# A change to a kernel

A Trainium2 kernel in Tile. Each change is traced through the code before it is run; then its result is given, and at the end why.

## The inputs

From the reference program:

~~~python
D_MODEL = 1024
BATCH = 1
SEQ = 2048
DEPTH = 1
N_META = 16
CHUNK = 64
N_PAD = CHUNK - N_META
DN_HEADS = 4
DN_DK = 128
DN_DV = 128
CONV_K = 4
GLA_HEADS = 4
GLA_DK = 64
GLA_DV = 128
GLA_RANK = 16
GLA_NORMALIZER = 16.0
D_FF = 4 * D_MODEL
EPS = 1e-6
DN_QK = DN_HEADS * DN_DK
DN_V = DN_HEADS * DN_DV
GLA_QK = GLA_HEADS * GLA_DK
GLA_V = GLA_HEADS * GLA_DV
MIX_WIDTH = DN_V + GLA_V
SPLITS = (DN_QK, DN_QK, DN_V, DN_V, DN_HEADS, DN_HEADS, GLA_QK, GLA_QK, GLA_V, GLA_V, GLA_RANK)
IN_WIDTH = DN_QK * 2 + DN_V * 2 + DN_HEADS * 2 + GLA_QK * 2 + GLA_V * 2 + GLA_RANK
kernel_name = "hymba_gdn_gla_hybrid"
_drawn_inputs = setup_inputs
def setup_inputs(seed: int = 0) -> dict:
    key = jax.random.key(seed)
    ks = jax.random.split(key, 20)
    f32 = jnp.float32
    x = jax.random.normal(ks[0], (BATCH, SEQ, D_MODEL), f32)
    meta_tokens = jax.random.normal(ks[1], (N_META, D_MODEL), f32)
    norm1_g = 1.0 + 0.02 * jax.random.normal(ks[2], (DEPTH, D_MODEL), f32)
    w_in = jax.random.normal(ks[3], (DEPTH, D_MODEL, IN_WIDTH), f32) * D_MODEL ** -0.5
    conv_w = jax.random.normal(ks[4], (DEPTH, CONV_K, 2 * DN_QK + DN_V), f32) * CONV_K ** -0.5
    a_log = jnp.log(jax.random.uniform(ks[5], (DEPTH, DN_HEADS), f32, 1.0, 16.0))
    dt = jnp.exp(jax.random.uniform(ks[6], (DEPTH, DN_HEADS), f32, math_log(0.001), math_log(0.1)))
    dt_bias = dt + jnp.log(-jnp.expm1(-dt))
    dn_norm_g = 1.0 + 0.02 * jax.random.normal(ks[7], (DEPTH, DN_DV), f32)
    gla_w2 = jax.random.normal(ks[8], (DEPTH, GLA_RANK, GLA_QK), f32) * GLA_RANK ** -0.5
    gla_b = 0.01 * jax.random.normal(ks[9], (DEPTH, GLA_QK), f32)
    gla_norm_g = 1.0 + 0.02 * jax.random.normal(ks[10], (DEPTH, GLA_DV), f32)
    w_out = jax.random.normal(ks[11], (DEPTH, MIX_WIDTH, D_MODEL), f32) * MIX_WIDTH ** -0.5
    norm2_g = 1.0 + 0.02 * jax.random.normal(ks[12], (DEPTH, D_MODEL), f32)
    w_up = jax.random.normal(ks[13], (DEPTH, D_MODEL, D_FF), f32) * D_MODEL ** -0.5
    w_down = jax.random.normal(ks[14], (DEPTH, D_FF, D_MODEL), f32) * D_FF ** -0.5
    final_norm_g = 1.0 + 0.02 * jax.random.normal(ks[15], (D_MODEL,), f32)
    return {"x": x, "meta_tokens": meta_tokens, "norm1_g": norm1_g, "w_in": w_in, "conv_w": conv_w,
            "a_log": a_log, "dt_bias": dt_bias, "dn_norm_g": dn_norm_g, "gla_w2": gla_w2, "gla_b": gla_b,
            "gla_norm_g": gla_norm_g, "w_out": w_out, "norm2_g": norm2_g, "w_up": w_up, "w_down": w_down,
            "final_norm_g": final_norm_g}
def setup_inputs(seed=0):
    import zlib
    import numpy as np
    out = dict(_drawn_inputs(seed))
    spreads = {}
    factors = {'dn_norm_g': 7.003,
     'gla_b': 8.0,
     'gla_norm_g': 6.291,
     'norm2_g': 3.431,
     'final_norm_g': 2.85}
    for name, (base, spread) in spreads.items():
        noise = np.random.default_rng([zlib.crc32(name.encode()), seed]).standard_normal(out[name].shape)
        drawn = base * np.exp(spread * noise) if base else spread * noise
        out[name] = __import__('jax').numpy.asarray(drawn.astype(out[name].dtype))
    for name, factor in factors.items():
        out[name] = (out[name] * factor).astype(out[name].dtype)
    return out
~~~

## The kernel

This version passes the check below. Parts that the changes do not touch are left out, as marked.

~~~python
from contextlib import ExitStack
import numpy as np
import concourse.bass as bass
import concourse.tile as tile
from concourse import mybir
from concourse._compat import with_exitstack
F32 = mybir.dt.float32
F32R = mybir.dt.float32r
I32 = mybir.dt.int32
AF = mybir.ActivationFunctionType
ALU = mybir.AluOpType
PSUM = bass.MemoryType.PSUM
DRAM = bass.MemoryType.DRAM
D = 1024
SEQ = 2048
NMETA = 16
EPS = 1e-6
TB = 512
NB = SEQ // TB
C = 128
NCH = SEQ // C
NK = D // 128
NTOK = 390
NEG = -1.0e30
HP = 300
SH = 2.0**-24
# ... lines 27 to 33 left out
@with_exitstack
def hybrid_kernel(ctx: ExitStack, tc: tile.TileContext, I: dict, out: bass.AP):
    nc = tc.nc
    V, A, G, T = nc.vector, nc.scalar, nc.gpsimd, nc.tensor
    cp = ctx.enter_context(tc.tile_pool(name="const", bufs=1))
    dp = ctx.enter_context(tc.tile_pool(name="scratch", bufs=1, space=DRAM))
    mmp = ctx.enter_context(tc.tile_pool(name="mmp", bufs=4, space=PSUM))
    wp = ctx.enter_context(tc.tile_pool(name="wts", bufs=2))
    wstack = ctx.enter_context(ExitStack())
    wk = wstack.enter_context(tc.tile_pool(name="work", bufs=2))
    def const(name, shape, src=None, dt=F32):
        t = cp.tile(shape, dt, name=name)
        if src is not None:
            nc.sync.dma_start(out=t, in_=src)
        return t
    ident = const("ident", [128, 128])
    ones = const("ones", [128, 128])
    G.memset(ones, 1.0)
    def mm(name):
        return mmp.tile([128, 512], F32, name=name, tag="mm")
    def h4(t):
        return t.rearrange("p (h c) -> p h c", h=4)
    def t512(name):
        return wk.tile([128, 512], F32, name=name, tag="t512", bufs=4)
    def k4(name, q=wk):
        return q.tile([128, D], F32, name=name, tag="k4", bufs=4)
    def av(name, dt=F32, q=wk):
        return q.tile([128, TB + 4], dt, name=name, tag="av", bufs=8)
    def act(name, q=wk):
        hi = q.tile([128, TB], F32R, name=f"{name}h", tag="ah", bufs=8)
        lo = q.tile([128, TB], F32R, name=f"{name}l", tag="al", bufs=8)
        return hi, lo
    def rsqrt(pool, name, ss, p, n, scale, eps, r=None):
        u = pool.tile([128, n], F32, name=f"{name}_u", tag=f"rsu{n}")
        V.tensor_scalar(out=u[:p], in0=ss, scalar1=scale, scalar2=eps, op0=ALU.mult, op1=ALU.add)
        if r is None:
            r = pool.tile([128, n], F32, name=f"{name}_r", tag=f"rsr{n}")
        G.tensor_tensor(out=r[:p], in0=u[:p], in1=mhalf[:p, 0:n], op=ALU.pow)
        return r
    mhalf = const("mhalf", [128, 16])
    G.memset(mhalf, -0.5)
    def wchunk(src, n, q=wp, eng=V):
        raw = wp.tile([128, 2, 512], F32, name="wraw", tag="wr", bufs=3)
        nc.sync.dma_start(out=raw[:, :, 0:n], in_=src)
        hi = q.tile([128, 2, 512], F32R, name="whi", tag="wh")
        lo = q.tile([128, 2, 512], F32R, name="wlo", tag="wl")
        with tc.high_priority(offset=HP):
            A.copy(out=hi[:, :, 0:n], in_=raw[:, :, 0:n])
            eng.tensor_tensor(
                out=lo[:, :, 0:n], in0=raw[:, :, 0:n], in1=hi[:, :, 0:n].bitcast(F32), op=ALU.subtract
            )
        return raw, hi, lo
    def split(src, hi, lo, scale=None):
        if scale is None:
            A.copy(out=hi, in_=src)
            V.tensor_tensor(out=lo, in0=src, in1=hi.bitcast(F32), op=ALU.subtract)
        else:
            A.activation(out=hi, in_=src, func=AF.Copy, scale=scale)
            V.scalar_tensor_tensor(out=lo, in0=src, scalar=scale, in1=hi.bitcast(F32), op0=ALU.mult, op1=ALU.subtract)
    def mm3(o, a, b, first, last):
        (ah, al), (bh, bl) = a, b
        T.matmul(o, lhsT=ah, rhs=bh, start=first, stop=False)
        T.matmul(o, lhsT=ah, rhs=bl, start=False, stop=False)
        T.matmul(o, lhsT=al, rhs=bh, start=False, stop=last)
    qkv_d = [dp.tile([128, 12, TB], F32, name=f"qkv_d{b}") for b in range(NB)]
    gv_d = [dp.tile([4, 128, 512], F32, name=f"gv_d{b}") for b in range(NB)]
    gate_d = [dp.tile([4, 128, 1024], F32, name=f"gate_d{b}") for b in range(NB)]
    gla_d = [dp.tile([128, 6, TB], F32, name=f"gla_d{b}") for b in range(NB)]
    gcr_d = [dp.tile([16, 128], F32, name=f"gcr_d{b}") for b in range(NB)]
    gcm_d = dp.tile([4, NMETA], F32, name="gcm_d")
    mix_d = [dp.tile([128, 8, TB], F32, name=f"mix_d{b}") for b in range(NB)]
    xs_d = [dp.tile([128, NK, TB], F32, name=f"xs_d{i}") for i in range(2)]
    sq_d = [dp.tile([128, 16, TB], F32, name=f"sq_d{i}") for i in range(7)]
    scan = ctx.enter_context(ExitStack())
    bps = scan.enter_context(tc.tile_pool(name="bps", bufs=4, space=PSUM))
    bp = scan.enter_context(tc.tile_pool(name="scan", bufs=1))
    def ps(name):
        return bps.tile([128, 512], F32, name=name, tag="ps")
    tri = bp.tile([128, 128], F32, name="tri")
    madd = bp.tile([128, 128], F32, name="madd")
    mint = bp.tile([128, 128], I32, name="mint")
    beta = [bp.tile([128, 4, 4], F32, name=f"beta{b}") for b in range(NB)]
    gct = [bp.tile([128, 4, 4], F32, name=f"gct{b}") for b in range(NB)]
    beta_m = bp.tile([NMETA, 1, 4], F32, name="beta_m")
    gct_m = bp.tile([NMETA, 1, 4], F32, name="gct_m")
    S = bp.tile([128, 4, 128], F32, name="S")
    Sg = bp.tile([128, 4, 128], F32, name="Sg")
    G.memset(Sg, 0.0)
    kqv_m = bp.tile([128, 12, NMETA], F32, name="kqv_m")
    gla_m = bp.tile([128, 4, NMETA], F32, name="gla_m")
    gv_m = bp.tile([NMETA, 512], F32, name="gv_m")
    def phase_a(b, kc, late=None):
        convw, tails, g1, ealog, dtb, w2, gb, rmask = kc
        meta = b == 0
        def log1p(e, p, shape, tag):
            q = t512("l1p") if shape == [512] else wk.tile([128] + shape, F32, name="l1p", tag=tag)
            V.tensor_scalar(out=q[:p], in0=e, scalar1=LOG1P[-1], scalar2=None, op0=ALU.mult)
            for ck in LOG1P[-2::-1]:
                yield False
                V.scalar_tensor_tensor(out=q[:p], in0=q[:p], scalar=ck, in1=e, op0=ALU.add, op1=ALU.mult)
            return q
        hT = {}
        def normless(k):
            if k not in hT:
                xk = t512("xk")
                nc.sync.dma_start(out=xk, in_=I["xT"][b, k])
                hT[k] = act("h")
                split(xk, *hT[k], g1[:, k : k + 1])
            return hT[k]
        rt = wk.tile([128, 4], F32, name="rt", tag="rt")
        rb = wk.tile([128, 512], F32, name="rb", tag="rb", bufs=1)
        if meta:
            hm = wk.tile([128, NK, 32], F32, name="hm", tag="hm", bufs=1)
# ... lines 147 to 151 left out
            eq = wk.tile([128, 2, NMETA], F32, name="eq", tag="eq", bufs=1)
        def stats():
            if late is not None:
                late(0)
            ss = wk.tile([128, 4], F32, name="ss", tag="ss")
            for t in range(4):
                xt = k4("xt")
                r0 = b * TB + t * 128
                nc.sync.dma_start(out=xt, in_=I["x"][r0 : r0 + 128, :])
                A.activation(out=xt, in_=xt, func=AF.Square, accum_out=ss[:, t : t + 1])
            rsqrt(wk, "n1", ss, 128, 4, 1.0 / D, EPS, rt)
            pb = mm("rstd_bc")
            for t in range(4):
                dg = wk.tile([128, 128], F32, name="dg", tag="dg")
                G.tensor_scalar(out=dg, in0=ident, scalar1=rt[:, t : t + 1], scalar2=None, op0=ALU.mult)
                T.matmul(pb[:, t * 128 : (t + 1) * 128], lhsT=ones, rhs=dg, start=True, stop=True)
            A.copy(out=rb, in_=pb)
            if meta:
                xm = k4("xm")
                G.memset(xm, 0.0)
                for q in range(4):
                    nc.sync.dma_start(out=xm[32 * q : 32 * q + NMETA, :], in_=I["meta"])
                ssm = wk.tile([128, 1], F32, name="ssm", tag="ssm", bufs=1)
                A.activation(out=xm, in_=xm, func=AF.Square, accum_out=ssm)
                rm = rsqrt(wk, "n1m", ssm, 128, 1, 1.0 / D, EPS)
                for half in range(2):
                    c0 = 64 * half
                    V.tensor_tensor(
                        out=eq[:, half, :], in0=ident[:, c0 : c0 + NMETA], in1=ident[:, c0 + 32 : c0 + 32 + NMETA], op=ALU.add
                    )
                V.tensor_scalar(out=eq, in0=eq, scalar1=rm, scalar2=None, op0=ALU.mult)
        stages = []
        def step(between):
            for job in list(stages):
                if between or not job[1]:
                    job[1] = next(job[0], None)
                    if job[1] is None:
                        stages.remove(job)
        def group(src, n, chan, evac, on_done, meta_n=0, on_meta=None, mid=None):
            banks = [mm("pa") for _ in range(4)]
            pm = ps("pmeta") if meta_n else None
            mh = meta_n // 2
            for kk in range(4):
                raw, wh, wl = wchunk(src[kk], n, eng=G if kk in (1, 2) else V)
                for j in range(4):
                    for k2 in range(2):
                        k = 2 * kk + k2
                        js = slice(j * 128, (j + 1) * 128)
                        h = normless(k)
                        w = (wh[:, k2, 0:n], wl[:, k2, 0:n])
                        if chan:
                            mm3(banks[j], [x[:, js] for x in w], h, k == 0, k == NK - 1)
                        else:
                            mm3(banks[j][:, 0:n], [x[:, js] for x in h], w, k == 0, k == NK - 1)
                step(False)
                for q in range(4 if meta_n else 0):
                    half, k2 = divmod(q, 2)
                    T.matmul(
                        pm[32 * q : 32 * q + 32, 0:mh],
                        lhsT=hm[:, 2 * kk + k2, :],
                        rhs=raw[:, k2, half * mh : (half + 1) * mh],
                        start=kk == 0,
                        stop=kk == 3,
                    )
            if mid is not None:
                mid()
            if meta_n:
                sb = k4("msb")
                V.tensor_copy(out=sb[:, 0:mh], in_=pm[:, 0:mh])
                po = ps("pmeta2")
                if chan:
                    for j in range(4):
                        c0 = j % 2 * 128
                        T.matmul(
                            po[:, j * NMETA : (j + 1) * NMETA], lhsT=sb[:, c0 : c0 + 128], rhs=eq[:, j // 2, :], start=True, stop=True
                        )
                else:
                    for half in range(2):
                        T.matmul(po[0:NMETA, half * mh : (half + 1) * mh], lhsT=eq[:, half, :], rhs=sb[:, 0:mh], start=True, stop=True)
                on_meta(po)
            st = [evac(j, banks[j]) for j in range(4)]
            step(True)
            for j in range(4):
                on_done(j, st[j])
        def scalars(sm, p, nt, bt, gc, gcr):
            w = [128, nt, 4]
            def tl(name):
                return wk.tile(w, F32, name=name, tag="sm4", bufs=8)
# ... lines 240 to 258 left out
            row = wk.tile([16, 128], F32, name="gcrow", tag="gcrow", bufs=1)
            V.tensor_copy(out=row[0:n, 0:p], in_=pr[0:n, 0:p])
            nc.sync.dma_start(out=gcr, in_=row[0:n, 0:p])
        def gla_decay(sm, p, nt, dst, done=None):
# ... lines 263 to 269 left out
            for j in range(2):
# ... lines 271 to 278 left out
                l = yield from log1p(e[:, 0:n], 128, [512] if n == 512 else [n], f"l1p_{n}")
                V.scalar_tensor_tensor(out=x[:, 0:n], in0=x[:, 0:n], scalar=0.0, in1=l[:, 0:n], op0=ALU.min, op1=ALU.subtract)
                V.tensor_tensor_scan(out=dst[j], data0=rmask[:, 0:n], data1=x[:, 0:n], initial=0.0, op0=ALU.mult, op1=ALU.add)
            if done is not None:
                done()
        sm = wk.tile([128, 4, 24], F32, name="sm", tag="sm")
        def evac_tok(t, pt):
            st = av("tok")
            A.activation(out=st[:, 0:NTOK], in_=pt[:, 0:NTOK], func=AF.Copy, scale=rt[:, t : t + 1])
            return st
        def gate_piece(y, t, c0, n):
            th = t512("gth")
            A.activation(out=th[:, 0:n], in_=y, func=AF.Tanh, scale=0.5)
            V.scalar_tensor_tensor(out=th[:, 0:n], in0=th[:, 0:n], scalar=1.0, in1=y, op0=ALU.add, op1=ALU.mult)
            nc.sync.dma_start(out=gate_d[b][t][:, c0 : c0 + n], in_=th[:, 0:n])
        def done_t0(t, st):
            V.tensor_copy(out=sm[:, t, :], in_=st[:, 0:24])
            nc.sync.dma_start(out=gv_d[b][t][:, 0:366], in_=st[:, 24:NTOK])
        def decays():
            bb = k4("bb").rearrange("p (j c) -> p j c", j=2)
            jobs = [
                scalars(sm, 128, 4, beta[b], gct[b], gcr_d[b]),
                gla_decay(sm, 128, 4, [bb[:, 0, :], bb[:, 1, :]], lambda: nc.sync.dma_start(out=gla_d[b][:, 4:6, :], in_=bb)),
            ]
            if meta:
                jobs.append(scalars(smm, NMETA, 1, beta_m, gct_m, gcm_d))
                jobs.append(gla_decay(smm, NMETA, 1, [gla_m[:, 2, :], gla_m[:, 3, :]]))
            stages.extend([g, next(g)] for g in jobs)
        def done_t1(t, st):
            nc.sync.dma_start(out=gv_d[b][t][:, 366:512], in_=st[:, 0:146])
            gate_piece(st[:, 146:NTOK], t, 0, 244)
        def meta_t0(pm):
            V.tensor_copy(out=smm[:NMETA, 0, :], in_=pm[:NMETA, 0:24])
            V.tensor_copy(out=gv_m[:, 0:366], in_=pm[:NMETA, 24:390])
        def meta_t1(pm):
            V.tensor_copy(out=gv_m[:, 366:512], in_=pm[:NMETA, 0:146])
        def evac_g(j, pt):
            st = av("gqk")
            V.scalar_tensor_tensor(out=st[:, 0:TB], in0=pt, scalar=0.125 if j < 2 else 1.0, in1=rb, op0=ALU.mult, op1=ALU.mult)
            return st
        def done_g(j, st):
            nc.sync.dma_start(out=gla_d[b][:, j, :], in_=st[:, 0:TB])
        def meta_g(pm):
            V.tensor_copy(out=gla_m[:, 0:2, :], in_=pm[:, 2 * NMETA : 4 * NMETA].rearrange("p (a b) -> p a b", a=2))
        def conv_group(i):
            def meta_c(pm):
# ... lines 325 to 328 left out
                y = wk.tile([128, 4, NMETA], F32, name="ym", tag="ym")
                z = wk.tile([128, 4, NMETA], F32, name="zm", tag="zm")
# ... lines 331 to 344 left out
            def evac_c(j, pt):
                raw = av("craw")
                V.tensor_tensor(out=raw[:, 3 : TB + 3], in0=pt, in1=rb, op=ALU.mult)
                return raw
            def done_c(j, raw):
                m = 4 * i + j
                V.tensor_copy(out=raw[:, 0:3], in_=tails[:, m, :])
                V.tensor_copy(out=tails[:, m, :], in_=raw[:, TB : TB + 3])
                y = t512("cy")
                A.activation(out=y, in_=raw[:, 0:TB], func=AF.Copy, scale=convw[:, m, 0:1])
                for q in range(1, 4):
                    V.scalar_tensor_tensor(
                        out=y, in0=raw[:, q : q + TB], scalar=convw[:, m, q : q + 1], in1=y, op0=ALU.mult, op1=ALU.add
                    )
                th = t512("cth")
                A.activation(out=th, in_=y, func=AF.Tanh, scale=0.5)
                V.scalar_tensor_tensor(out=y, in0=th, scalar=1.0, in1=y, op0=ALU.add, op1=ALU.mult)
                nc.sync.dma_start(out=qkv_d[b][:, m, :], in_=y)
            group(I["wch"][i], 512, True, evac_c, done_c, 512 if meta else 0, meta_c)
        if meta:
            smm = wk.tile([128, 1, 24], F32, name="smm", tag="smm", bufs=1)
            raw_m = wk.tile([128, 12, NMETA + 3], F32, name="raw_m", tag="raw_m", bufs=1)
            G.memset(raw_m, 0.0)
        group(I["wtk"][0], NTOK, False, evac_tok, done_t0, NTOK if meta else 0, meta_t0, stats)
        if late is not None:
            late(1)
        decays()
        for i in range(3):
            conv_group(i)
        if late is not None:
            late(2)
        group(I["wch"][3], 512, True, evac_g, done_g, 512 if meta else 0, meta_g)
        group(I["wtk"][1], NTOK, False, evac_tok, done_t1, 146 if meta else 0, meta_t1)
        group(I["wtk"][2], NTOK, False, evac_tok, lambda t, st: gate_piece(st[:, 0:NTOK], t, 244, NTOK))
        group(I["wtk"][3], NTOK, False, evac_tok, lambda t, st: gate_piece(st[:, 0:NTOK], t, 634, NTOK))
        assert not stages
    def b2k(name, tag, bufs, dt=F32):
        return bp.tile([128, 4, 128], dt, name=name, tag=tag, bufs=bufs)
    ATs = [bp.tile([128, 4, 128], F32, name=f"AT{i}") for i in range(1)]
    V4s = [bp.tile([128, 4, 128], F32, name=f"V4{i}") for i in range(2)]
    for t in ATs + V4s:
        G.memset(t, 0.0)
    def bc4(a, n, p=128):
        return a.unsqueeze(2).broadcast_to([p, 4, n])
    def dn_pre(c):
        p = C if c is not None else NMETA
        r = {}
        gcb = b2k("gcb", "gcb", 2)
        if c is not None:
            b, t = divmod(c, 4)
            kqv = bp.tile([128, 12, 128], F32, name="kqv", tag="kqv", bufs=2)
# ... lines 396 to 405 left out
        ss = bp.tile([128, 8], F32, name="ss8", tag="ss8", bufs=2)
# ... lines 407 to 409 left out
        n8 = 4
        if c is not None:
            n8 = 8
            pq = ps("pq")
# ... lines 414 to 419 left out
        nkh = bp.tile([128, 4], F32, name="nkh", tag="nkh", bufs=2)
        V.tensor_scalar(out=nkh[:p], in0=ss[:p, 0:4], scalar1=0.5, scalar2=2 * EPS, op0=ALU.mult, op1=ALU.add)
        V.tensor_tensor(out=nkh[:p], in0=nkh[:p], in1=rk[:p, 0:4], op=ALU.mult)
        brk2 = bp.tile([128, 4], F32, name="brk2", tag="brk2", bufs=3)
        V.tensor_tensor(out=brk2[:p], in0=rk[:p, 0:4], in1=rk[:p, 0:4], op=ALU.mult)
        V.tensor_tensor(out=brk2[:p], in0=brk2[:p], in1=bt[:p], op=ALU.mult)
        nbrk2 = bp.tile([128, 4], F32, name="nbrk2", tag="nbrk2", bufs=2)
        V.tensor_scalar(out=nbrk2[:p], in0=brk2[:p], scalar1=-1.0, scalar2=None, op0=ALU.mult)
        if c is not None:
            rq = bp.tile([128, 4], F32, name="rq", tag="rq", bufs=3)
            V.tensor_scalar(out=rq, in0=rk[:, 4:8], scalar1=float(128**-0.5), scalar2=None, op0=ALU.mult)
            r["rq"] = rq
        ngc = bp.tile([128, 4], F32, name="ngc", tag="ngc", bufs=2)
        V.tensor_scalar(out=ngc[:p], in0=gc[:p], scalar1=-1.0, scalar2=None, op0=ALU.mult)
        egd = bp.tile([128, 4], F32, name="egd", tag="egd", bufs=2)
        V.tensor_tensor(out=egd[:p], in0=gcb[:p, :, p - 1], in1=ngc[:p], op=ALU.add)
        A.activation(out=egd[:p], in_=egd[:p], func=AF.Exp)
        kdt = b2k("kdt", "kdt", 2)
        V.tensor_tensor(out=kdt[:p], in0=h4(pk)[:p], in1=bc4(egd[:p], 128, p), op=ALU.mult)
# ... lines 439 to 442 left out
        V.tensor_tensor(out=nkv[:p], in0=h4(pv)[:p], in1=bc4(nkh[:p], 128, p), op=ALU.mult)
# ... lines 444 to 452 left out
        U = b2k("U", "U", 2)
        for h in range(4):
            V.scalar_tensor_tensor(
                out=U[:p, h, 0:p], in0=h4(pkk)[:p, h, 0:p], scalar=nbrk2[:p, h : h + 1], in1=gm[:p, h, 0:p], op0=ALU.mult, op1=ALU.mult
            )
        if c is not None:
            pqk = ps("pqk")
            for h in range(4):
# ... lines 461 to 466 left out
    def dn_inverse(rs, vts):
        meta = rs[0]["c"] is None
        nq = 1 if meta else 4
        w = NMETA if meta else 32
        L = 4 * nq * len(rs)
        name = "m" if meta else str(rs[0]["c"])
        d1 = dp.tile([L, w, w], F32, name=f"inv_u{name}")
        d2 = dp.tile([L, w, w], F32, name=f"inv_v{name}")
# ... lines 475 to 479 left out
        v = bp.tile([32, 1024], F32, name="inv_v", tag="inv_v", bufs=1)
        tm = bp.tile([32, 256], F32, name="inv_t", tag="inv_t", bufs=1)
# ... lines 482 to 539 left out
    def post(po, scale, gate, mix):
        sq = b2k("sq", "tmp", 6)
        ms = bp.tile([128, 4], F32, name="ms", tag="ms", bufs=2)
        for h in range(4):
            A.activation(out=sq[:, h, :], in_=h4(po)[:, h, :], func=AF.Square, accum_out=ms[:, h : h + 1])
        if scale is not None:
            V.tensor_tensor(out=ms, in0=ms, in1=scale, op=ALU.mult)
            V.tensor_tensor(out=ms, in0=ms, in1=scale, op=ALU.mult)
        f = rsqrt(bp, "f", ms, 128, 4, 1.0 / 128, EPS)
        if scale is not None:
            V.tensor_tensor(out=f, in0=f, in1=scale, op=ALU.mult)
        for h in range(4):
# ... lines 552 to 554 left out
    def dn_rec(r, gate, mix, first):
# ... lines 556 to 558 left out
        A.activation(out=egc[:, :, 0:p], in_=gcb[:, :, 0:p], func=AF.Exp)
        if c is not None:
            kg = b2k("kg", "tmp", 6)
            qg = b2k("qg", "tmp", 6)
# ... lines 563 to 565 left out
            for h in range(4):
                T.matmul(h4(pk)[:, h, :], lhsT=kg[:, h, :], rhs=S[:, h, :], start=True, stop=True)
            V.tensor_tensor(out=rr, in0=rr, in1=h4(pk), op=ALU.subtract)
        py = ps("py")
        for h in range(4):
            T.matmul(h4(py)[:p, h, :], lhsT=vt[:p, h, 0:p], rhs=rr[:p, h, :], start=True, stop=True)
        vs = b2k("vs", "tmp", 6)
        V.tensor_tensor(out=vs[:p], in0=h4(py)[:p], in1=bc4(brk2[:p], 128, p), op=ALU.mult)
        if c is not None:
            po = ps("po")
            for h in range(4):
                T.matmul(h4(po)[:, h, :], lhsT=qg[:, h, :], rhs=S[:, h, :], start=True, stop=False)
                T.matmul(h4(po)[:, h, :], lhsT=r["at"][:, h, :], rhs=vs[:, h, :], start=False, stop=True)
        pu = ps("pu")
        for h in range(4):
# ... lines 581 to 583 left out
        else:
            for h in range(4):
                V.scalar_tensor_tensor(
                    out=S[:, h, :], in0=S[:, h, :], scalar=egc[:, h, p - 1 : p], in1=h4(pu)[:, h, :], op0=ALU.mult, op1=ALU.add
                )
        if c is not None:
            post(po, r["rq"], gate, mix)
    NRM = 1.0 / 16.0
    def gla_meta():
        n = NMETA
        kd = bp.tile([128, 2, 192], F32, name="kd", tag="kd", bufs=1)
        bv = gla_m[:, 2:4, :]
        V.tensor_tensor(out=kd[:, :, 0:n], in0=bv[:, :, n - 1 : n].broadcast_to([128, 2, n]), in1=bv, op=ALU.subtract)
        A.activation(out=kd[:, :, 0:n], in_=kd[:, :, 0:n], func=AF.Exp, scale=NRM)
        V.tensor_tensor(out=kd[:, :, 0:n], in0=kd[:, :, 0:n], in1=gla_m[:, 0:2, :], op=ALU.mult)
# ... lines 599 to 601 left out
        kdt = bp.tile([128, 2, 128], F32, name="gkdt", tag="gkdt", bufs=1)
# ... lines 603 to 616 left out
    def gla(c, gate, mix):
        b, t = divmod(c, 4)
        gl = bp.tile([128, 6, 128], F32, name="gl", tag="gl", bufs=1)
        nc.sync.dma_start(out=gl, in_=gla_d[b][:, :, t * 128 : (t + 1) * 128])
        gv = bp.tile([128, 512], F32, name="gv", tag="gv", bufs=1)
        nc.sync.dma_start(out=gv, in_=gv_d[b][t])
        def c64(x):
            return x.rearrange("p j (n c) -> p j n c", c=64)
        def t1k(name):
            return bp.tile([128, 2, 128], F32, name=name, tag="g1k", bufs=4)
        bv = gl[:, 4:6, :]
        b4 = c64(bv)
        dq = t1k("dq")
        V.tensor_tensor(out=c64(dq), in0=b4, in1=b4[:, :, :, 32:33].broadcast_to([128, 2, 2, 64]), op=ALU.subtract)
        qi = bp.tile([128, 2, 128], F32, name="qi", tag="qi", bufs=1)
        ki = bp.tile([128, 2, 128], F32, name="ki", tag="ki", bufs=1)
        A.activation(out=qi, in_=dq, func=AF.Exp, scale=NRM)
        A.activation(out=ki, in_=dq, func=AF.Exp, scale=-NRM)
        V.tensor_tensor(out=qi, in0=qi, in1=gl[:, 0:2, :], op=ALU.mult)
        V.tensor_tensor(out=ki, in0=ki, in1=gl[:, 2:4, :], op=ALU.mult)
        eb = t1k("eb")
        A.activation(out=eb, in_=bv, func=AF.Exp, scale=NRM)
        dl = t1k("dl")
        V.tensor_tensor(out=c64(dl), in0=b4[:, :, :, 63:64].broadcast_to([128, 2, 2, 64]), in1=b4, op=ALU.subtract)
        A.activation(out=dl, in_=dl, func=AF.Exp, scale=NRM)
        qg = bp.tile([128, 2, 192], F32, name="gqg", tag="gqg", bufs=1)
        kd = bp.tile([128, 2, 192], F32, name="kd", tag="kd", bufs=1)
        for lo, co in ((0, 0), (128, 64)):
            G.tensor_tensor(out=qg[:, :, lo : lo + 64], in0=gl[:, 0:2, co : co + 64], in1=eb[:, :, co : co + 64], op=ALU.mult)
            G.tensor_tensor(out=kd[:, :, lo : lo + 64], in0=gl[:, 2:4, co : co + 64], in1=dl[:, :, co : co + 64], op=ALU.mult)
        ga = bp.tile([128, 2], F32, name="gall", tag="gall", bufs=2)
        V.tensor_tensor(out=ga, in0=eb[:, :, 63], in1=eb[:, :, 127], op=ALU.mult)
# ... lines 649 to 651 left out
        at = ATs[0]
# ... lines 653 to 674 left out
        kdt = bp.tile([128, 2, 128], F32, name="gkdt", tag="gkdt", bufs=1)
        A.copy(out=kdt, in_=pt[:, 0:256].rearrange("p (a b) -> p a b", a=2))
        po = ps("pog")
        for h in range(4):
            j, rr = h // 2, slice(64 * (h % 2), 64 * (h % 2) + 64)
            T.matmul(h4(po)[:, h, :], lhsT=at[:, 2 * (h % 2) + h // 2, :], rhs=gv[:, h * 128 : (h + 1) * 128], start=True, stop=False)
            T.matmul(h4(po)[:, h, :], lhsT=qg[:, j, 0:128], rhs=Sg[:, h, :], start=False, stop=True)
        pu = ps("pgu")
        for h in range(4):
# ... lines 684 to 702 left out
    def scan_meta():
        r = dn_pre(None)
        dn_inverse([r], [V4s[0]])
        dn_rec(r, None, None, True)
        gla_meta()
    late_mix = []
    after = []
    def run_after():
        while after:
            after.pop(0)()
    def flush_mix(keep=0):
        while len(late_mix) > keep:
            c, i, mix = late_mix.pop(0)
            b, t = divmod(c, 4)
            pm = ps("pmix")
            for h in range(4):
                T.transpose(h4(pm)[:, h, :], mix[:, h, :], ident)
            mt = b2k("mixt", "tmp", 6)
            A.copy(out=mt, in_=h4(pm))
            nc.sync.dma_start(out=mix_d[b][:, 4 * i : 4 * i + 4, t * 128 : (t + 1) * 128], in_=mt)
    def scan_pair(c0):
# ... lines 724 to 727 left out
        for r in rs:
            c = r["c"]
            b, t = divmod(c, 4)
            for i in (1, 0):
# ... lines 732 to 734 left out
                if i == 0:
                    if c == c0:
                        dn_levels(rs)
                    dn_rec(r, gate, mix, False)
                else:
                    gla(c, gate, mix)
                flush_mix()
                late_mix.append((c, i, mix))
        if c0 + 2 == NCH:
            flush_mix()
    def square_sum(tot, x, first, tmp, eng=G):
        if first:
            A.activation(out=tot, in_=x, func=AF.Square)
            return
        sq = tmp("sqk")[:, 0 : x.shape[-1]]
        A.activation(out=sq, in_=x, func=AF.Square)
        eng.tensor_tensor(out=tot, in0=tot, in1=sq, op=ALU.add)
    def products(chunks, mov, bank, chunk=None):
        banks = [bank("pc") for _ in range(4)]
        last = len(chunks) - 1
        for c, src in enumerate(chunks):
            if chunk is None:
                _, wh, wl = wchunk(src, 512)
                ws = [(wh[:, k2], wl[:, k2]) for k2 in range(2)]
            else:
                ws = chunk(src)
            order = [(j, k2) for j in range(4) for k2 in range(2)] if chunk is None else [(j, k2) for k2 in range(2) for j in range(4)]
            for j, k2 in order:
                w = [x[:, j * 128 : (j + 1) * 128] for x in ws[k2]]
                mm3(banks[j], w, mov[2 * c + k2], c == 0 and k2 == 0, c == last and k2 == 1)
        return banks
    small1 = [
        lambda name: wk.tile([128, 128], F32, name=name, tag="dg"),
        lambda name: wk.tile([128, 4], F32, name=name, tag={"n3_u": "rsu4", "n3_r": "rsr4"}[name]),
    ]
    def phase_c(b, kc, spill=None):
# ... lines 771 to 783 left out
        tot = cp.tile([128, 512], F32, name="tot", tag="tot", bufs=1)
        for half in range(2):
            banks = products([I["wo"][half, kk] for kk in range(4)], mx, mm)
            for j in range(4):
                k = 4 * half + j
# ... lines 789 to 794 left out
        v = cp.tile([128, 512], F32, name="vb", tag="vb", bufs=1)
        def norm():
            pv = mm("pv")
            T.matmul(pv, lhsT=ones, rhs=tot, start=True, stop=True)
            V.tensor_scalar(out=v, in0=pv, scalar1=SH / D, scalar2=SH * EPS, op0=ALU.mult, op1=ALU.add)
            for k in range(NK):
                (V if k < 4 else G).tensor_tensor(out=acc[k], in0=acc[k], in1=v, op=ALU.mult)
            V.scalar_tensor_tensor(out=tot, in0=v, scalar=EPS * D / 128, in1=v, op0=ALU.mult, op1=ALU.mult)
        def finish(small=small1, ys=None):
# ... lines 804 to 816 left out
            for k in range(NK):
                x = acc[k]
                if spill is not None:
                    x = ys("y1")
                    nc.sync.dma_start(out=x, in_=spill[:, k, :])
                V.scalar_tensor_tensor(out=x, in0=x, scalar=fg[:, k : k + 1], in1=v, op0=ALU.mult, op1=ALU.mult)
                if spill is not None:
                    nc.sync.dma_start(out=out[128 * k : 128 * (k + 1), b * TB : (b + 1) * TB], in_=x)
                elif k % 2:
                    o = out[128 * (k - 1) : 128 * (k + 1), b * TB : (b + 1) * TB].rearrange("(k p) t -> p k t", k=2)
                    nc.sync.dma_start(out=o, in_=xp[k // 2])
        for g in range(8):
            banks = products([I["wup"][g, kk] for kk in range(4)], h2, mm)
            sq = []
            for j in range(4):
                rl = t512("rl")
                A.activation(out=rl, in_=banks[j], func=AF.Relu, scale=SH)
                V.scalar_tensor_tensor(out=rl, in0=banks[j], scalar=0.0, in1=rl, op0=ALU.max, op1=ALU.mult)
                o = [av(f"av{x}", F32R)[:, 0:TB] for x in "hl"]
                split(rl, *o)
                sq.append(o)
            if g == 0:
                norm()
            for half in range(2):
                banks = products([I["wdn"][g, half, kk] for kk in range(2)], sq, mm)
                for j in range(4):
                    x = acc[4 * half + j]
                    V.tensor_tensor(out=x, in0=x, in1=banks[j], op=ALU.add)
                    if g == 7:
                        square_sum(tot, x, False, t512)
                        if spill is not None:
                            nc.sync.dma_start(out=spill[:, 4 * half + j, :], in_=x)
        after.append(finish)
    def wo_block(b, kc, mx, x, tot, bank, f512, chunk, dgt, rsp):
# ... lines 851 to 856 left out
        for half in range(2):
            banks = products([I["wo"][half, kk] for kk in range(4)], mx, bank, chunk)
            for j in range(4):
                k = 4 * half + j
# ... lines 861 to 866 left out
    def token_scale(terms, bank, dgt, rsp, eps, n=512):
# ... lines 868 to 871 left out
        for x in terms:
            for t in range(nt):
                o = pf[0][:, t : t + 1] if len(terms) == 1 else pf[t][:, 0:1]
                T.matmul(o, lhsT=x[:, t * 128 : (t + 1) * 128], rhs=ones[:, 0:1], start=x is terms[0], stop=x is terms[-1])
        f = rsp("n3_r")
        w = nt // len(pf)
# ... lines 878 to 881 left out
        G.tensor_tensor(out=f[:, 0:nt], in0=u[:, 0:nt], in1=mhalf[:, 0:nt], op=ALU.pow)
# ... lines 883 to 887 left out
            else:
                A.activation(out=dg, in_=ident, func=AF.Copy, scale=f[:, t : t + 1])
            T.matmul(pb[:, t * 128 : (t + 1) * 128], lhsT=ones, rhs=dg, start=True, stop=True)
        return pb[:, 0:n]
    def last_pair(kc, wk_close):
        g2, fg, gain = kc
        mm2p = ctx.enter_context(tc.tile_pool(name="mm2", bufs=4, space=PSUM))
        turn = [0]
        def bank2(name):
            return mm2p.tile([128, 512], F32, name=name, tag="mm")
        def bank(name):
            turn[0] ^= 1
            return bank2(name) if turn[0] else mm(name)
        opa_s, raw_s = ctx.enter_context(ExitStack()), ctx.enter_context(ExitStack())
        opa = opa_s.enter_context(tc.tile_pool(name="opa", bufs=1, side="right", reuse_waits="tile"))
        def operand(pool, name):
            return [
                tuple(pool.tile([128, TB], F32R, name=f"{name}{x}", tag=f"o{x}", bufs=8) for x in "hl") for _ in range(4)
            ]
        raw = raw_s.enter_context(tc.tile_pool(name="raw", bufs=1, side="right", reuse_waits="tile"))
        def r512(name, tag, bufs, dt=F32):
            return raw.tile([128, TB], dt, name=name, tag=tag, bufs=bufs)
        def chunk1(src):
            o = []
            for k2 in range(2):
                w = w3p.tile([128, 512], F32, name="w3", tag="w3", bufs=2)
                nc.sync.dma_start(out=w, in_=src[:, k2, :])
                hi, lo = [w3p.tile([128, 512], F32R, name=f"w3{x}", tag=f"w3{x}", bufs=3) for x in "hl"]
                with tc.high_priority(offset=HP):
                    A.copy(out=hi, in_=w)
                    V.tensor_tensor(out=lo, in0=w, in1=hi.bitcast(F32), op=ALU.subtract)
                o.append((hi, lo))
            return o
        w3_s = ctx.enter_context(ExitStack())
        w3p = w3_s.enter_context(tc.tile_pool(name="w3", bufs=1, side="right", reuse_waits="tile"))
        x2 = [r512("x2", "x2", 8) for _ in range(NK)]
        x3 = [r512("x3", "x3", 8) for _ in range(NK)]
        mx = operand(opa, "mx") + operand(opa, "mx")
        small3 = [
            lambda name: raw.tile([128, 128], F32, name=name, tag="t1", bufs=4),
            lambda name: raw.tile([128, 4], F32, name=name, tag=name, bufs=1),
        ]
        tot3 = r512("tot3", "tot3", 1)
        f512 = lambda name: r512(name, "t1", 4)
        wo_block(2, kc, mx, x2, tot3, bank2, f512, chunk1, *small3)
        mx = operand(opa, "mx") + operand(opa, "mx")
        tot3 = r512("tot3", "tot3", 1)
        wo_block(3, kc, mx, x3, tot3, bank2, f512, chunk1, *small3)
        w3_s.close()
        y1_d = dp.tile([128, NK, TB], F32, name="y1_d")
        phase_c(1, kc, y1_d)
        ops = {}
        def make(name, pool, src):
            ops[name] = operand(pool, name)
            for (hi, lo), x in zip(ops[name], src):
                split(x, hi, lo)
        b11, b21, b12, b22 = x2[0:4], x2[4:8], x3[0:4], x3[4:8]
        t1 = [r512("t1", "t1", 4) for _ in range(4)]
        make("B11", opa, b11)
        make("B21", opa, b21)
        def comb(o, a, b, op=ALU.subtract):
            for x, y, z in zip(o, a, b):
                V.tensor_tensor(out=x, in0=y, in1=z, op=op)
# ... lines 951 to 956 left out
        opb = opb_s.enter_context(tc.tile_pool(name="opb", bufs=1, reuse_waits="tile"))
        s7t = [opb.tile([128, 2, 512], F32, name="s7", tag="s7", bufs=2)]
        def part(name, x):
            return [opb.tile([128, TB], F32R, name=f"{name}{x}", tag=f"{name}{x}", bufs=4) for _ in range(4)]
        parts = {n: part(n[:-1], n[-1]) for n in ("B22h", "T2h", "T2l", "T1h", "T1l", "T3h", "T3l", "T4h", "T4l", "B22l")}
        for name, src in (("T2", b11), ("T1", t1), ("T3", b12), ("B22", b22), ("T4", b21)):
            ops[name] = list(zip(parts[name + "h"], parts[name + "l"]))
            for (hi, lo), x in zip(ops[name], src):
                split(x, hi, lo)
        raw_s.close()
        ev = ctx.enter_context(tc.tile_pool(name="ev", bufs=1, side="right", reuse_waits="tile"))
        def e512(name, tag, bufs, dt=F32):
            return ev.tile([128, TB], dt, name=name, tag=tag, bufs=bufs)
        def wpair(hi, lo, x):
            with tc.high_priority(offset=HP):
                A.copy(out=hi, in_=x)
                V.tensor_tensor(out=lo, in0=x, in1=hi.bitcast(F32), op=ALU.subtract)
        def wtile():
            return [wp.tile([128, 2, 512], F32R, name=f"w7{x}", tag=f"w{x}") for x in "hl"]
        for g in range(16):
            ra, rc = [wp.tile([128, 2, 512], F32, name="w7", tag="wr", bufs=3) for _ in range(2)]
            nc.sync.dma_start(out=ra, in_=I["up7"][g][:, 0:2, :])
            nc.sync.dma_start(out=rc, in_=I["up7"][g][:, 2:4, :])
            s12 = s7t.pop() if s7t else opb.tile([128, 2, 512], F32, name="s7", tag="s7", bufs=2)
            s34 = opb.tile([128, 2, 512], F32, name="s7", tag="s7", bufs=2)
# ... lines 982 to 985 left out
            with tc.high_priority(offset=HP):
                V.tensor_tensor(out=s12[:, 0], in0=rc[:, 0], in1=rc[:, 1], op=ALU.add)
                V.tensor_tensor(out=s12[:, 1], in0=s12[:, 0], in1=ra[:, 0], op=ALU.subtract)
            hi, lo = wtile()
            wpair(hi, lo, s12)
            w["S1"], w["S2"] = [(hi[:, i], lo[:, i]) for i in range(2)]
            with tc.high_priority(offset=HP):
                V.tensor_tensor(out=s34[:, 0], in0=ra[:, 0], in1=rc[:, 0], op=ALU.subtract)
                V.tensor_tensor(out=s34[:, 1], in0=ra[:, 1], in1=s12[:, 1], op=ALU.subtract)
            hi, lo = wtile()
            wpair(hi, lo, s34)
            w["S3"], w["S4"] = [(hi[:, i], lo[:, i]) for i in range(2)]
            hi, lo = [e512("w22", f"w22{x}", 1, F32R) for x in "hl"]
            wpair(hi, lo, rc[:, 1])
            w["A22"] = (hi, lo)
            def prod(a, b):
                o = bank("p7")
                for k in range(4):
                    js = slice(k * 128, (k + 1) * 128)
                    mm3(o, [x[:, js] for x in w[a]], ops[b][k], k == 0, k == 3)
                return o
            def emit(name, x):
                A.activation(out=x, in_=x, func=AF.Square)
                nc.sync.dma_start(out=sq_d[name][:, g, :], in_=x)
            def kept(name):
                return e512(name, "x", 16)
# ... lines 1012 to 1035 left out
            c1, c3, c2 = kept("c1"), kept("c3"), kept("c2")
            V.tensor_tensor(out=c1, in0=q12, in1=q11, op=ALU.subtract)
            V.tensor_tensor(out=c3, in0=q22, in1=q12, op=ALU.subtract)
            V.tensor_tensor(out=c2, in0=c3, in1=q11, op=ALU.add)
            V.tensor_tensor(out=q21, in0=q21, in1=c2, op=ALU.subtract)
            for i, x in ((3, c1), (4, c3), (5, c2), (6, q21)):
                nc.sync.dma_start(out=sq_d[i][:, g, :], in_=x)
            if g == 0:
                small = [
                    lambda name: ev.tile([128, 128], F32, name=name, tag="dge", bufs=2),
                    lambda name: ev.tile([128, 4], F32, name=name, tag=name, bufs=1),
# ... lines 1047 to 1049 left out
        dn = ctx.enter_context(tc.tile_pool(name="dn", bufs=1, reuse_waits="tile"))
        E, S4 = [], {}
        def split_s4(g):
            hi = dn.tile([128, 512], F32R, name="s4h", tag="s4h", bufs=16)
            A.copy(out=hi, in_=E[g])
            if g in (1, 9):
                lo = dn.tile([128, 512], F32R, name="s4l", tag="s4l", bufs=2)
            else:
                lo = opa.tile([128, 512], F32R, name="s4l", tag="oh" if g < 8 else "ol", bufs=8)
            V.tensor_tensor(out=lo, in0=E[g], in1=hi.bitcast(F32), op=ALU.subtract)
            S4[g] = (hi, lo)
        def d512(name, bufs=1):
            return dn.tile([128, 512], F32, name=name, tag=name, bufs=bufs)
        tots = [d512("tot7", 2) for _ in range(2)]
        sq0, fb0 = [[d512(x, 2) for _ in range(2)] for x in ("sq7", "fb7")]
        s10 = [dn.tile([128, 512], F32, name='s1', tag='s1', bufs=2) for _ in range(2)]
        br0 = [dn.tile([128, 2, 512], F32, name="br", tag="br", bufs=4) for _ in range(4)]
        y = {}
        def moving(srcs, g, cols=slice(0, TB)):
            m = len(srcs)
            n = cols.stop - cols.start
            br = br0.pop(0) if br0 else dn.tile([128, 2, 512], F32, name="br", tag="br", bufs=4)
            for i, q in enumerate(srcs):
                nc.sync.dma_start(out=br[:, i, 0:n], in_=sq_d[q][:, g, cols])
            hi, lo = [dn.tile([128, 2, 512], F32R, name=f"b{x}", tag=f"b{x}", bufs=2) for x in "hl"]
            wpair(hi[:, 0:m, 0:n], lo[:, 0:m, 0:n], br[:, 0:m, 0:n])
            return [(hi[:, i, 0:n], lo[:, i, 0:n]) for i in range(m)]
        def step(banks, ws, bs, g):
            for o, (ah, al), b in zip(banks, ws, bs):
                for m in range(4):
                    js = slice(m * 128, (m + 1) * 128)
                    mm3(o[m], (ah[:, js], al[:, js]), b, g == 0, g == 15)
        def halves(hi, lo):
            return [(hi[:, i], lo[:, i]) for i in range(2)]
        def wraw(g, sel):
            r = wp.tile([128, 2, 512], F32, name="w7", tag="wr", bufs=3)
            nc.sync.dma_start(out=r, in_=I["dn7"][g][:, sel, :])
            return r
        def banks8():
            return [[mm("p7") for _ in range(4)], [bank2("p7") for _ in range(4)]]
        def yt(name):
            y[name] = [e512(name, "x", 16) for _ in range(4)]
            return y[name]
        def residual(o, blk, m0):
            for m in range(4):
                t = e512("xr", "r", 4)
                nc.sync.dma_start(out=t, in_=xs_d[blk][:, m0 + m, :])
                V.tensor_tensor(out=o[m], in0=o[m], in1=t, op=ALU.add)
        bk = banks8()
        for g in range(16):
# ... lines 1100 to 1104 left out
            E.append(opa.tile([128, 512], F32, name="ek", tag="oh" if g < 8 else "ol", bufs=8))
# ... lines 1106 to 1113 left out
        for g in range(16):
            r = wraw(g, slice(2, 4))
            t = s10.pop(0) if s10 else dn.tile([128, 512], F32, name="s1", tag="s1", bufs=2)
# ... lines 1117 to 1121 left out
            step(bk, halves(hi, lo), moving((3, 6), g), g)
            V.tensor_tensor(out=E[g], in0=E[g], in1=t, op=ALU.subtract)
            if g % 2:
                split_s4(g)
# ... lines 1126 to 1132 left out
        for g in range(16):
            a11 = dn.tile([128, 512], F32, name="a11", tag="a11", bufs=3)
            nc.sync.dma_start(out=a11, in_=I["dn7"][g][:, 0, :])
            r = wraw(g, slice(2, 4))
            t = dn.tile([128, 2, 512], F32, name="s3", tag="s3", bufs=1)
            with tc.high_priority(offset=HP):
                V.tensor_tensor(out=t[:, 1], in0=a11, in1=r[:, 0], op=ALU.subtract)
                V.tensor_tensor(out=t[:, 0], in0=r[:, 1], in1=t[:, 1], op=ALU.subtract)
            hi, lo = wtile()
            wpair(hi, lo, t)
# ... lines 1143 to 1156 left out
        small7 = [
            lambda name: dn.tile([128, 128], F32, name=name, tag="dg7", bufs=2),
            lambda name: dn.tile([128, 4], F32, name=name, tag=name, bufs=2),
        ]
        sqt = lambda name: sq0.pop(0) if sq0 else d512("sq7", 2)
        def outputs(blk, top, low, cs, fb, engs):
            fs = (fb0.pop(0) if fb0 else d512("fb7", 2))[:, 0 : cs.stop - cs.start]
            A.copy(out=fs, in_=fb)
            for k in range(NK):
                x = (top if k < 4 else low)[k % 4][:, cs]
                V.scalar_tensor_tensor(out=x, in0=x, scalar=fg[:, k : k + 1], in1=fs, op0=ALU.mult, op1=ALU.mult)
                c0 = (2 + blk) * TB
                nc.sync.dma_start(out=out[128 * k : 128 * (k + 1), c0 + cs.start : c0 + cs.stop], in_=x)
        def final2():
            for k in range(NK):
                square_sum(tots[0], (c11 + c21)[k], k == 0, sqt)
            fb = token_scale(tots[0], bank2, *small7, EPS)
            outputs(0, c11, c21, slice(0, TB), fb, None)
        def final3(h):
            cs = slice(256 * h, 256 * h + 256)
            t = tots[1][:, cs]
            more = [t]
            for m in range(4):
# ... lines 1180 to 1184 left out
                else:
                    square_sum(t, x, False, sqt, V if h else G)
            fb = token_scale(more, bank2, *small7, EPS, 256)
            outputs(1, c12, c22, cs, fb, None)
# ... lines 1189 to 1206 left out
    def small(name, shape, src=None):
        t = wk.tile(shape, F32, name=name, bufs=1)
        if src is not None:
            nc.sync.dma_start(out=t, in_=src)
        return t
    g1 = small("g1", [128, NK], I["g1"])
# ... lines 1213 to 1254 left out
def _layout(i):
# ... lines 1256 to 1258 left out
    def tiles(w, groups):
        n = w.shape[1] // groups
        return c(w.reshape(-1, 2, 128, n, groups).transpose(3, 0, 2, 1, 4))
# ... lines 1262 to 1264 left out
    a = {
        "x": x,
        "xT": x.reshape(NB, TB, NK, 128).transpose(0, 2, 3, 1),
        "meta": np.asarray(i["meta_tokens"]),
        "metaT": np.asarray(i["meta_tokens"]).reshape(NMETA, NK, 128).transpose(2, 1, 0),
        "wch": tiles(np.concatenate([dk, dq, dv, gq, gk], axis=1), 512),
# ... lines 1271 to 1292 left out
def build(arrays):
    import concourse.bacc as bacc
    nc = bacc.Bacc("TRN2", target_bir_lowering=False, num_devices=1)
    ins = {
        k: nc.dram_tensor(f"in_{k}_dram", v.shape, mybir.dt.from_np(v.dtype), kind="ExternalInput").ap()
        for k, v in arrays.items()
    }
    out = nc.dram_tensor("out_0_dram", (D, SEQ), F32, kind="ExternalOutput").ap()
    with tile.TileContext(nc, schedule_with_timeline_sim=True) as tc:
        hybrid_kernel(tc, ins, out)
    return nc
def kernel(**inputs):
    from concourse.bass_utils import run_bass_kernel_spmd
    arrays = _layout(inputs)
    nc = build(arrays)
    r = run_bass_kernel_spmd(nc, [{f"in_{k}_dram": v for k, v in arrays.items()}], core_ids=[0])
    return np.ascontiguousarray(r.results[0]["out_0_dram"].reshape(D, SEQ).T).reshape(1, SEQ, D)
~~~

## The check

Each version is built for the chip and then run in the instruction-level simulator with its race detector on. The run must end, and the outputs must be finite and agree with the reference within bounds. A version can fail by a data race, a semaphore race, a deadlock, NaN or inf, wrong values, a read of memory that it has not written, or a refusal by the build. The simulator fills memory that was never written with NaN and refuses most reads of bytes that still belong to an earlier tile. Tile gives a tile its slot at its first write; tiles of one tag take their slots in the order in which the code first writes them, while other ready work may be reordered; a deadlock over slots is found when the kernel is built. The race detector takes semaphore waits and drains, with what follows from them, as order. Queue order serves between TensorE's matmuls and transposes, except in the row-tile case below; on another engine it does not order a compute instruction's write after an earlier compute instruction's read, whatever the distance. It also counts as data races, when nothing orders them, two engines on one PSUM bank and 32-partition quadrant, reads included; two matmuls from different row tiles of one tiling mode into one bank and quadrant; and two Pool instructions in which different Q7 cores both read or both write the same 16 partitions, the cores being counted from each operand's start partition. A wait on an engine's compute instruction covers its earlier compute instructions. Most reads of SBUF or PSUM bytes last written under another tensor's name are refused, padding included.

## Change 1, to the kernel above

~~~diff
--- before.py
+++ after.py
@@ -58,7 +58,7 @@
     def k4(name, q=wk):
         return q.tile([128, D], F32, name=name, tag="k4", bufs=4)
     def av(name, dt=F32, q=wk):
-        return q.tile([128, TB + 4], dt, name=name, tag="av", bufs=8)
+        return q.tile([128, TB + 4], dt, name=name, tag="av", bufs=7)
     def act(name, q=wk):
         hi = q.tile([128, TB], F32R, name=f"{name}h", tag="ah", bufs=8)
         lo = q.tile([128, TB], F32R, name=f"{name}l", tag="al", bufs=8)
@@ -72,16 +72,24 @@
         return r
     mhalf = const("mhalf", [128, 16])
     G.memset(mhalf, -0.5)
-    def wchunk(src, n, q=wp, eng=V):
+    def wchunk(src, n, q=wp, eng=V, save=None, saved=None, third=False):
         raw = wp.tile([128, 2, 512], F32, name="wraw", tag="wr", bufs=3)
         nc.sync.dma_start(out=raw[:, :, 0:n], in_=src)
         hi = q.tile([128, 2, 512], F32R, name="whi", tag="wh")
-        lo = q.tile([128, 2, 512], F32R, name="wlo", tag="wl")
+        if third:
+            lo = wk.tile([128, 2, 512], F32R, name="wlo", tag="wl3", bufs=1)
+        else:
+            lo = q.tile([128, 2, 512], F32R, name="wlo", tag="wl")
+        if saved is not None:
+            nc.sync.dma_start(out=lo[:, :, 0:n].bitcast(F32), in_=saved[:, :, 0:n])
         with tc.high_priority(offset=HP):
             A.copy(out=hi[:, :, 0:n], in_=raw[:, :, 0:n])
-            eng.tensor_tensor(
-                out=lo[:, :, 0:n], in0=raw[:, :, 0:n], in1=hi[:, :, 0:n].bitcast(F32), op=ALU.subtract
-            )
+            if saved is None:
+                eng.tensor_tensor(
+                    out=lo[:, :, 0:n], in0=raw[:, :, 0:n], in1=hi[:, :, 0:n].bitcast(F32), op=ALU.subtract
+                )
+        if save is not None:
+            nc.sync.dma_start(out=save[:, :, 0:n], in_=lo[:, :, 0:n].bitcast(F32))
         return raw, hi, lo
     def split(src, hi, lo, scale=None):
         if scale is None:
@@ -104,6 +112,7 @@
     mix_d = [dp.tile([128, 8, TB], F32, name=f"mix_d{b}") for b in range(NB)]
     xs_d = [dp.tile([128, NK, TB], F32, name=f"xs_d{i}") for i in range(2)]
     sq_d = [dp.tile([128, 16, TB], F32, name=f"sq_d{i}") for i in range(7)]
+    lo_d = [[dp.tile([128, 2, 512], F32, name=f"lo_d{i}{k}") for k in range(4)] for i in range(8)]
     scan = ctx.enter_context(ExitStack())
     bps = scan.enter_context(tc.tile_pool(name="bps", bufs=4, space=PSUM))
     bp = scan.enter_context(tc.tile_pool(name="scan", bufs=1))
@@ -187,12 +196,16 @@
                     job[1] = next(job[0], None)
                     if job[1] is None:
                         stages.remove(job)
+        count = [0]
         def group(src, n, chan, evac, on_done, meta_n=0, on_meta=None, mid=None):
             banks = [mm("pa") for _ in range(4)]
             pm = ps("pmeta") if meta_n else None
             mh = meta_n // 2
+            gi = count[0]
+            count[0] += 1
             for kk in range(4):
-                raw, wh, wl = wchunk(src[kk], n, eng=G if kk in (1, 2) else V)
+                d = lo_d[gi][kk]
+                raw, wh, wl = wchunk(src[kk], n, eng=G if kk in (1, 2) else V, **{"save" if meta else "saved": d}, third=(4 * gi + kk) % 3 == 2)
                 for j in range(4):
                     for k2 in range(2):
                         k = 2 * kk + k2
@@ -912,7 +925,7 @@
             for k2 in range(2):
                 w = w3p.tile([128, 512], F32, name="w3", tag="w3", bufs=2)
                 nc.sync.dma_start(out=w, in_=src[:, k2, :])
-                hi, lo = [w3p.tile([128, 512], F32R, name=f"w3{x}", tag=f"w3{x}", bufs=3) for x in "hl"]
+                hi, lo = [w3p.tile([128, 512], F32R, name=f"w3{x}", tag=f"w3{x}", bufs=3 if x == "h" else 2) for x in "hl"]
                 with tc.high_priority(offset=HP):
                     A.copy(out=hi, in_=w)
                     V.tensor_tensor(out=lo, in0=w, in1=hi.bitcast(F32), op=ALU.subtract)
~~~

### Trace

1. The diff, hunk by hunk.
 - `av`: tag "av" in pool `wk` goes from 8 slots to 7, each for `TB + 4` = 516 floats = 2064 bytes per partition, padded to 2080.
 - `wchunk`: gains `save`, `saved`, `third`. With `third`, `lo` moves to `wk` tag "wl3", one slot of 4096 bytes. With `saved`, `lo` is filled by a DMA from DRAM instead of a subtract. With `save`, `lo` is stored by a DMA.
 - `lo_d`: 8 x 4 new DRAM tiles of [128, 2, 512] F32.
 - `group`: a counter `gi` per `phase_a` call chooses `lo_d[gi][kk]`; `meta` (b == 0) saves, other blocks load.
 - `chunk1`: tag "w3l" goes from 3 slots to 2; "w3h" stays at 3.

2. Counter and indices. Are eight rows enough? The `group` calls of one `phase_a` are `wtk[0]`, three `conv_group(i)`, `wch[3]`, `wtk[1]`, `wtk[2]`, `wtk[3]`: 8 calls, gi = 0..7. `count = [0]` is made anew in each `phase_a`. The last index is `lo_d[7][3]`, in bounds. Widths per gi are 390, 512, 512, 512, 512, 390, 390, 390 in every block, as `n` does not depend on b. Closed.

3. Saved data: who writes `lo_d` first? With `meta` true, `nc.sync.dma_start(out=save[:, :, 0:n], ...)` writes columns 0:n of each of the 32 tiles. Later blocks read the same 0:n. The source `src[kk]` is the same weight, so hi and lo match the earlier pair. Tile tracks the DRAM tile's write and read and puts a completion wait between them; the Trainium skill states that a DMA reading an earlier DMA's result needs that wait. The order of blocks in the left-out caller is not printed, but `meta = b == 0` sits beside the meta tiles that the scan needs first. No fault is visible.

4. Operand legality. Both sides of the new DMAs are F32 by `.bitcast(F32)`, so no cast is asked of the sync queue; the Trainium skill reserves casting for GpSimd, and none occurs here. The bits in `lo` came from a F32R write at save time, so the reloaded pattern is what the matmul took in block 0. Neither end is in PSUM. Each row part is a contiguous run, 128 partitions outermost. Closed, apart from any builder check on F32R producers, which no printed line shows.

5. `third` slots. (4*gi + kk) % 3 == 2 picks sequence numbers 2, 5, 8, ..., 29. For number 2 (gi 0, kk 2) `lo` uses "wl3"; numbers 0, 1 and 3 use the two "wl" slots. Number 5 (gi 1, kk 1) must wait for number 2's last matmul and, in block 0, its store. The matmuls of chunk 2 depend on hi, lo 2, `normless` and the banks, none of which needs number 5. There is no cycle. The tile is written over 0:n before any read of 0:n. Closed.

6. "w3l" at two slots. `chunk1` makes two lo tiles per chunk, and `products` then consumes them with k2 outermost. First chunk: slots 0 and 1. Second chunk: the k2=0 lo waits for the first chunk's k2=0 matmuls, which need no later lo. The middle and last chunks are alike. Two live lo tiles in two slots; only overlap is lost. Closed.

7. Space. `wk` gains 4096 and loses 2080, net +2016 bytes per partition; `w3` loses 2048. The totals cannot be formed, since pool members are left out. Growth is small, and the sum is skipped.

8. "av" at seven slots in phase A. `st = [evac(j, banks[j]) for j in range(4)]` holds four tiles, then `on_done` consumes them in order. The fifth to seventh of the next group take free slots, and the eighth waits for one of the first group's tiles, whose readers are DMAs and vector work independent of the eighth. Closed here.

9. "av" at seven slots in `phase_c`. How many are alive at once? In each of the 8 g trips, four j trips make `o = [av(f"av{x}", F32R)[:, 0:TB] for x in "hl"]`, so `sq` holds 4 x 2 = 8 tiles, all given to `products(I["wdn"][g, half, kk] ..., sq, mm)` for half 0 and half 1. For g = 0, label the tiles h0, l0, h1, l1, h2, l2, h3, l3. If all seven slots are free, they go to h0, l0, h1, l1, h2, l2 and h3, and l3 must take the slot of whichever of them is released first. (`q=wk` was bound at definition, so `av` serves the same pool here.)

10. Can one of them, say h0, be released before l3 is written? h0 is `mov[0]` for c = 0, k2 = 0 in both halves. Its last reads are in half 1, chunk 0, the `mm3` calls into half 1's banks. Those banks come from `mm`, tag "mm", with `bufs=4`: `banks = [bank("pc") for _ in range(4)]`. Half 0 occupies the four slots, so half 1's bank 0 can be written only after one of half 0's banks is released.

11. What releases a half 0 bank, say bank 0? The add `V.tensor_tensor(out=x, in0=x, in1=banks[j], op=ALU.add)` reads it after its accumulation. That accumulation ends at c = 1, k2 = 1 with `mov[2 * c + k2]` = `mov[3]` = (h3, l3). The second matmul of `mm3`, `rhs=bl`, reads l3. So l3's write waits for a release such as h0's, h0's release for half 1's matmuls, those for a half 0 bank, and that bank for l3. The cycle is closed.

12. Could reordering break it? Tiles of one tag are first written in code order, so half 1's banks cannot precede half 0's. Could another slot free up instead? h0 .. h3 are all read by half 1 as well, so no one of the seven is freed earlier. At a middle trip, g = 4, the preceding seven tiles drain and the same eight are then needed; at g = 7 likewise. The left-out part of `phase_c` (lines 771 to 783, 789 to 794 and, in `finish`, 804 to 816) cannot change the slot count or these printed consumers. The call `phase_c(1, kc, y1_d)` in `last_pair` is printed, so the code is traced in every build.

13. Weighing. The new DRAM path, the third lo slot and the shorter "w3l" ring show no fault in the printed lines. The "av" ring keeps eight tiles live with seven slots, on every schedule, and its cycle through the four "mm" banks is complete. A space refusal is possible only through unformed totals and ranks lower. The forecast is a deadlock over slots, found while the kernel is built.

Verdict before the run: it deadlocks (chance of passing: 3 in 100).

### Result

The version deadlocked.

~~~text
DeadlockException: Deadlock detected!
Tile acc_15038 (needed by I-15042, InstDMACopy from kernel.py::787) is waiting for a slot of tag 'k4' of pool 'work' (bufs=4); all of that tag's slots are held by acc_10131, acc_10132, acc_10133, acc_10134.
Tile avl_10648 (needed by I-10650, InstTensorTensor from kernel.py::97) is waiting for a slot of tag 'av' of pool 'work' (bufs=7); all of that tag's slots are held by avh_10626, avh_10633, avh_10640, avh_10647, avl_10627, avl_10634, avl_10641.
Tile whi_10767 (needed by I-10769, InstTensorCopy from kernel.py::86) is waiting for a slot of tag 'wh' of pool 'wts' (bufs=2); all of that tag's slots are held by whi_10699, whi_10737.
Tile pc_10731 (needed by I-10741, InstMatmult from kernel.py::103) is waiting for a slot of tag 'mm' of pool 'mmp' (bufs=4); all of that tag's slots are held by pc_10663, pc_10664, pc_10665, pc_10666.
Tile wraw_10863 (needed by I-10864, InstDMACopy from kernel.py::77) is waiting for a slot of tag 'wr' of pool 'wts' (bufs=3); all of that tag's slots are held by wraw_10765, wraw_10803, wraw_10833.
If the tiles on a line above must be live at the same time, raise bufs= for their tag or give some of them another tag.
  line 1320, in kernel: nc = build(arrays)
  line 1314, in build: with tile.TileContext(nc, schedule_with_timeline_sim=True) as tc:
~~~

## Trying a fix

Steps 9 to 11 found it. The message's avl_10648 is l3; the seven holders, four avh and three avl, are h0 to l2. pc_10731 is half 1's bank, kept out by pc_10663 to pc_10666 of half 0. The repair can supply an eighth slot; "wl3" lies idle in `phase_c`.

~~~diff
--- before.py
+++ after.py
@@ -846,5 +846,6 @@
                 A.activation(out=rl, in_=banks[j], func=AF.Relu, scale=SH)
                 V.scalar_tensor_tensor(out=rl, in0=banks[j], scalar=0.0, in1=rl, op0=ALU.max, op1=ALU.mult)
-                o = [av(f"av{x}", F32R)[:, 0:TB] for x in "hl"]
+                o = [av("avh", F32R)[:, 0:TB]]
+                o.append(av("avl", F32R)[:, 0:TB] if j < 3 else wk.tile([128, TB], F32R, name="avl", tag="wl3", bufs=1))
                 split(rl, *o)
                 sq.append(o)
~~~

Each trip now needs seven "av" slots and one "wl3" slot, so all eight operands can live through both halves, and the next trip waits only for finished matmuls. The 2048-byte tile fits the 4096-byte slot, so no pool grows beyond the failing version. `phase_a` uses "wl3" only in its own chunks, which end without `phase_c`. What remains is the growth of `work` by 2016 bytes and left-out users of "av"; both weigh moderately. Chance of passing: 83 in 100.

The patched version passed the check.

The run confirms that the eighth place ends the deadlock and that this version's space fits; the patched version was not run on a chip. The seven holders are h0 to h3 and l0 to l2, where the text before the patch says "h0 to l2". The patch cures the fault and keeps every hunk. `phase_c`'s l3 and `phase_a`'s third `lo` now share one slot, so each waits for the readers of the one before it. The try's statement that `phase_a`'s chunks end without `phase_c` rests on left-out lines, since what `late` runs and the order of the phases are not printed; the pass shows only that the sharing makes no deadlock in this build.

## Why change 1 failed

The deciding rule, that a tile keeps its slot until all its accessors, here its readers, are done, fits the message and the code. With four "mm" slots for both passes, tiles that are all read by two `products` passes need a place each, in one tag or in several, because the second pass waits for banks that the first can free only with the last tile. Before the change `bufs=8` protected these lines: 4 x 2 = 8 tiles of `sq` fitted the "av" ring exactly.

On a chip. The build stops while the instructions are being ordered, so no program exists and nothing reaches a chip.

The trace in hindsight. The forecast was right, and steps 9 to 11 decided it.

Step 3 left the caller's block order unread, and step 7 left the space totals unformed. The patched version keeps the save and load through `lo_d`, the "wl3" slot, the two-slot "w3l" and the seven-slot "av", and adds no slot. Its pass therefore settles step 3's doubt for the simulator, and step 7's for these totals. It also bears out steps 5, 6 and 8, and settles step 4's doubt about F32R reloaded by DMA for this build. No run tested any of these hunks alone.

To carry over. When a change lowers `bufs` on a shared tag, count the live tiles at every user of that tag, not only the nearest: "av" holds four tiles per `group` but eight in `sq`, which two passes over four PSUM slots both read.
